# A change to a kernel

A Trainium2 kernel in raw Bass. Each change is traced through the code before it is run; then its result is given, and at the end why.

## The inputs

From the reference program:

~~~python
D_MODEL = 1024
BATCH = 1
SEQ = 512
DEPTH = 1
CHUNK = 64
Q_BLOCK = 128
EPS = 1e-6
POOL_WIDTH = D_MODEL // 4
POOL_WINDOWS = (2, 4, 8, 16)
POOL_GROUPS = len(POOL_WINDOWS)
POOL_GROUP = POOL_WIDTH // POOL_GROUPS
GLA_WIDTH = D_MODEL // 4
GLA_HEADS = 4
GLA_HEAD_DIM = GLA_WIDTH // GLA_HEADS
GLA_GATE_RANK = 16
GLA_TAU = 16.0
FOX_WIDTH = D_MODEL - POOL_WIDTH - GLA_WIDTH
FOX_HEAD_DIM = 64
FOX_HEADS = FOX_WIDTH // FOX_HEAD_DIM
D_FF = ((-(-8 * D_MODEL // 3)) + 255) // 256 * 256
IN_SIZES = (POOL_WIDTH,
            GLA_WIDTH, GLA_WIDTH, GLA_WIDTH, GLA_WIDTH,
            GLA_GATE_RANK,
            FOX_WIDTH, FOX_WIDTH, FOX_WIDTH,
            FOX_HEADS)
IN_WIDTH = sum(IN_SIZES)
MLA_HEADS = 8
MLA_NOPE = 64
MLA_ROPE = 32
MLA_V = 64
MLA_Q_RANK = 384
MLA_KV_RANK = 256
ROPE_BASE = 10000.0
MLA_WIDTH = MLA_HEADS * MLA_V
DSA_HEADS = 8
DSA_HEAD_DIM = 64
DSA_WIDTH = DSA_HEADS * DSA_HEAD_DIM
IDX_HEADS = 8
IDX_DIM = 32
TOPK_MAX = 256
REL_BUCKETS = 32
def setup_inputs(seed=0):
    out = dict(first_inputs(seed))
    for name, value in second_inputs(seed + 1).items():
        if name != "x":
            out[name + "_2"] = value
    return out
def setup_inputs(seed=0):
    import zlib
    import numpy as np
    out = dict(_drawn_inputs(seed))
    spreads = {}
    factors = {'ln1': 3.177,
     'b_a': 3.667,
     'gla_gn': 7.651,
     'ln2': 3.874,
     'norm_g_2': 4.293,
     'g_q_lat_2': 8.0,
     'g_kv_lat_2': 8.0}
    for name, (base, spread) in spreads.items():
        noise = np.random.default_rng([zlib.crc32(name.encode()), seed]).standard_normal(out[name].shape)
        drawn = base * np.exp(spread * noise) if base else spread * noise
        out[name] = __import__('jax').numpy.asarray(drawn.astype(out[name].dtype))
    for name, factor in factors.items():
        out[name] = (out[name] * factor).astype(out[name].dtype)
    return out
~~~

## The kernel

This version passes the check below. Parts that the changes do not touch are left out, as marked.

~~~python
from contextlib import ExitStack
import numpy as np
import concourse.bass as bass
from concourse import mybir
from concourse.alu_op_type import AluOpType as ALU
F32 = mybir.dt.float32
F32R = mybir.dt.float32r
BF16 = mybir.dt.bfloat16
ACT = mybir.ActivationFunctionType
AX = mybir.AxisListType.X
D = 1024
T = 512
# ... lines 13 to 21 stand in the diff
NTILES = 1296
BIG = 1.0e30
GONE = -3.0e38
REL = 640
NST, NW = 3, 4
RANKS = 3
LN_EXP = "natural_log_exp_and_others"
OFF = {1: 0, 2: 256, 3: 640}
O_POOL, O_GQ, O_GK, O_GV, O_GG, O_GA = 0, 256, 512, 768, 1024, 1280
O_FQ, O_FK, O_FV, O_FF = 1296, 1808, 2320, 2832
P_QL, P_CKV, P_KR, P_ZA = 0, 384, 640, 672
P_QB, P_KB, P_VB, P_ZB = 1184, 1696, 2208, 2720
P_QI, P_KI, P_WI, P_GA, P_GB = 3232, 3488, 3520, 3528, 4552
VEC = {}
_at = 0
for _name, _n in (("ln1", 8), ("ln2", 8), ("ln_f", 8), ("norm_g_2", 8), ("final_g_2", 8),
                  ("pool_scale", 2), ("b_a", 2), ("gla_gn", 2), ("g_q_lat_2", 3),
                  ("g_kv_lat_2", 2), ("b_f", 1)):
    VEC[_name] = (_at, _n)
    _at += _n
NVEC = _at
class Signal:
    def __init__(self, sem, by=1):
        self.sem, self.by, self.n, self.total, self.value = sem, by, 0, 0, {}
    def tick(self, *names):
        self.n += self.by
        for name in names:
            self.value[name] = self.n
        return self.sem, self.by
    def __call__(self, name=None):
        return self, name
    def start_over(self):
        self.total, self.n = self.n, 0
class Queue:
    def __init__(self, e, counting=False):
        self.e, self.counting, self.passed = e, counting, {}
    def wait_ge(self, *points):
        if self.counting:
            return
        need = {}
        for point in points:
            if point is None:
                continue
            signal, name = point
            value = signal.total if name is None else signal.value[name]
            if value > max(self.passed.get(id(signal), 0), need.get(id(signal), (0, 0))[1]):
                need[id(signal)] = signal, value
        for key, (signal, value) in need.items():
            self.passed[key] = value
            self.e.wait_ge(signal.sem, value)
class Counting:
    def skip(self, *args, **kw):
        return self
    matmul = transpose = activation = tensor_tensor = tensor_scalar = scalar_tensor_tensor = skip
    tensor_copy = tensor_reduce = tensor_tensor_scan = tensor_tensor_reduce = reciprocal = skip
    memset = preload_act_table_set = max = match_replace = dma_start = then_inc = skip
class Ring:
    def __init__(self, bufs):
        self.bufs, self.free, self.n = bufs, [None] * len(bufs), 0
    def ready(self, count=1):
        return all(self.free[(self.n + i) % len(self.bufs)] != "taken" for i in range(count))
    def take(self):
        i = self.n % len(self.bufs)
        self.n += 1
        free = self.free[i]
        assert free != "taken", "a buffer is taken before it was released"
        self.free[i] = "taken"
        return i, self.bufs[i], free
    def give(self, i, point):
        self.free[i] = point
def weave(main, side, per):
    due = 0.0
    live = True
    rates = per if isinstance(per, list) else [per]
    for n, _ in enumerate(main):
        due += rates[min(n, len(rates) - 1)]
        while live and due >= 1:
            due -= 1
            got = next(side, "end")
            live = got != "end"
# ... lines 102 to 111 left out
def cols(c0, n=128):
    return tuple(range(c0, c0 + n))
# ... lines 114 to 120 left out
def build(nc, wall, xT, vecs, wa, wp, relb, cf, cph, coh, cb, scratch, outT):
    plan = []
    ctx = ExitStack()
    with ctx:
        KB = 1024
        place = {"at": 16896}
        def at(name, shape, dt, off):
            return nc.alloc_sbuf_tensor_at(name, shape, dt, offset=off)
        def fixed(name, shape, dt=F32):
            size = int(np.prod(shape[1:])) * (2 if dt == BF16 else 4)
            t = at(name, shape, dt, place["at"])
            place["at"] += (size + 31) // 32 * 32
# ... lines 133 to 137 left out
        WH = fixed("WH", [128, NW, UT * 128], F32R)
        WL = fixed("WL", [128, NW, UT * 128], F32R)
        ident = fixed("ident", [128, 128])
        RT_at = place["at"]
        RT = fixed("RT", [128, T])
        bias_2 = at("bias_2", [128, 384], F32, RT_at)
        f_rows = at("f_rows", [24, T], F32, RT_at)
# ... lines 145 to 150 left out
        Rf_at = place["at"]
        Rf = fixed("Rf", [128, T])
        rtok = fixed("rtok", [128, 24])
        SS = at("SS", [128, 6, 512], F32, place["at"])
        acc0 = fixed("acc0", [128, T])
        acc1_at = place["at"]
        acc = [acc0, fixed("acc1", [128, T])]
        sq_at = [place["at"], place["at"] + 4 * T]
        sqb = [fixed("sq0", [128, T]), fixed("sq1", [128, T])]
        tmp_at = place["at"]
        tmpb = [fixed("tmp0", [128, T]), fixed("tmp1", [128, T])]
        tmp_r = [at(f"tmp{i}_r", [128, T], F32R, tmp_at + 4 * T * i) for i in range(2)]
# ... lines 163 to 166 left out
        w_sm = at("w_sm", [128, NK, 32], F32, acc1_at + KB)
        rbs = fixed("rbs", [32, 8])
        wa_sb = at("wa_sb", [128, 256], F32, Rf_at)
        wp_sb = at("wp_sb", [128, 2, 128], F32, Rf_at + KB)
        gmask = at("gmask", [128, 128], F32, acc1_at)
        gones = at("gones", [128, 128], F32, acc1_at + 512)
        R = (place["at"] + 511) // 512 * 512
        assert R + 94 * KB <= 229368, R + 94 * KB - 229368
        def sub(name, shape, dt, off):
            return at(name, shape, dt, R + int(off * KB))
# ... lines 177 to 222 left out
        c_p, c_u2 = at("c_p", [128, 256], F32, Rf_at), at("c_u2", [128, 256], F32, Rf_at + KB)
        c_u3 = at("c_u3", [128, 256], F32, RT_at)
# ... lines 225 to 238 left out
        sq0, sq1 = (at(f"sq{i}_late", [128, T], F32R, o) for i, o in enumerate(sq_at))
# ... lines 240 to 246 left out
        YAH = sub("YAH", [128, 4, T], F32R, 36)
        YAL = sub("YAL", [128, 4, T], F32R, 44)
        a_q = [sub(f"a_q{i}", [128, T], F32, 52 + 4 * i) for i in range(4)]
        a_k = [sub(f"a_k{i}", [128, T], F32, 54 + 4 * i) for i in range(4)]
        a_v = sub("a_v", [128, 4, T], F32, 68)
        a_half = [sub(f"a_h{i}", [128, T], F32, o) for i, o in enumerate((8, 10, 4, 6, 68, 70, 72, 74))]
        YBH = sub("YBH", [128, 4, T], F32R, 52)
        YBL = sub("YBL", [128, 4, T], F32R, 60)
        zb = [sub(f"zb{i}", [128, T], F32, 76 + 2 * i) for i in range(2)]
        Pc = [sub(f"Pc{i}", [128, T], F32, o) for i, o in enumerate((80, 82, 0))]
        g_late = [sub(f"g_late{i}", [128, T], F32, 80 + 2 * i) for i in range(4)]
        RQ = sub("RQ", [128, T], F32, 42)
        RK = sub("RK", [128, T], F32, 50)
        oh = sub("oh", [32, REL], F32, 36)
        brow = sub("brow", [8, REL], F32, 39)
        MGH = sub("MGH", [128, 8, T], F32R, 0)
        MGL = sub("MGL", [128, 8, T], F32R, 16)
        rows = nc.dram_tensor("rows", (8, REL), F32, kind="Internal").ap()
        bank = [ctx.enter_context(nc.psum_tensor(f"bank{i}", [128, 512], F32)) for i in range(8)]
        signals = []
        def signal(name, by=1):
            signals.append(Signal(ctx.enter_context(nc.semaphore(name)), by))
            return signals[-1]
        x_in = [signal(f"x_in{c}", 16) for c in range(NK)]
        w_in = [signal(f"w_in{k}", 16) for k in range(NST)]
        vecs_in, consts_in, rel_in = signal("vecs_in", 16), signal("consts_in", 16), signal("rel_in", 16)
        rows_in, stack_in = signal("rows_in", 16), [[signal(f"stack_in{i}{hl}", 16) for hl in range(2)] for i in range(2)]
        rope_in, row_out = signal("rope_in", 16), signal("row_out", 16)
        index_in = [signal(f"index_in{j}", 16) for j in range(2)]
        keys_in = signal("keys_in", 16)
        copies_out = [signal(f"copies_out{h}", 16) for h in range(8)]
        bias_in = [signal(f"bias_in{i}", 16) for i in range(2)]
        y_out, y_out_a = signal("y_out", 16), signal("y_out_a", 16)
        w_first = signal("w_first", 16)
        w_hi, w_low_v, w_low_g = signal("w_hi"), signal("w_low_v"), signal("w_low_g")
        fill = signal("fill")
        hi, low = signal("hi"), signal("low")
        square, square_v, total_v, total_g = signal("square"), signal("square_v"), signal("total_v"), signal("total_g")
        dense, sums = signal("dense"), signal("sums")
        norm_a, norm_v = signal("norm_a"), signal("norm_v")
        out_v, out_a = signal("out_v"), signal("out_a")
        tanh, silu = signal("tanh"), signal("silu")
        forget_p, forget_a, forget_v = signal("forget_p"), signal("forget_a"), signal("forget_v")
        stack_a, stack_v = signal("stack_a"), signal("stack_v")
        bstack_a, bstack_v = signal("bstack_a"), signal("bstack_v")
        bstack_in = [signal(f"bstack_in{i}", 16) for i in range(3)]
        gla_p, gla_a, gla_v = signal("gla_p"), signal("gla_a"), signal("gla_v")
        pool_p, pool_a, pool_v, pool_g = signal("pool_p"), signal("pool_a"), signal("pool_v"), signal("pool_g")
        logits, turned, mixed = signal("logits"), signal("turned"), signal("mixed")
        row_max, neg_max, exps, moved = signal("row_max"), signal("neg_max"), signal("exps"), signal("moved")
        inverse, share_v, share_a = signal("inverse"), signal("share_v"), signal("share_a")
        gated_v = signal("gated_v")
        gate_up, gate_up_g, merge = signal("gate_up"), signal("gate_up_g"), signal("merge")
        norm2_v, norm2_a = signal("norm2_v"), signal("norm2_a")
        w_neg, w_low_d = signal("w_neg"), [signal(f"w_low_d{i}", 16) for i in range(NW)]
        block_add = signal("block_add")
        block_hi, block_low = signal("block_hi"), signal("block_low")
        block_in, block_sum = [signal(f"block_in{i}", 16) for i in range(6)], [signal(f"block_sum{i}", 16) for i in range(4)]
        product_end, partial, corner = signal("product_end"), signal("partial"), signal("corner")
        istack_a, istack_v = signal("istack_a"), signal("istack_v")
        idx_p, idx_a, idx_v, topk = signal("idx_p"), signal("idx_a"), signal("idx_v"), signal("topk")
        masked = signal("masked")
        rope, row_p, row_a = signal("rope"), signal("row_p"), signal("row_a")
        last_a, last_v, last_g = signal("last_a"), signal("last_v"), signal("last_g")
        def vec(name, c):
            return V[:, VEC[name][0] + c:VEC[name][0] + c + 1]
        steps = []
        known = set()
        NU = NTILES // UT
        unit_low, unit_end, unit_at = {}, {}, {}
        slots = {"next": 0, "user": [None] * (2 * NW)}
        NUP = NU - 2 * (NPAIR - OLD_PAIRS)
        block_at, managed, line_up = {}, set(), []
        count = {"tile": 0, "split": 0, "unit": 0}
        now = {"low": w_low_v, "due": 0.0, "per": 0.0, "product": None, "ahead": NST, "look": 2}
        first, behind = [], []
        d_ring, s_ring, t_ring, y_ring = Ring(bank[0:2]), Ring(bank[2:4]), Ring(bank[4:6]), Ring(bank[6:8])
        sq_ring, tmp_ring = Ring(sqb), Ring(tmpb)
        def do(kind, **kw):
            steps.append((kind, kw))
        def slot(n, user):
            at_s = slots["next"] % (2 * NW)
            slots["next"] += n
            before = slots["user"][at_s:at_s + n]
            slots["user"][at_s:at_s + n] = [user] * n
            return at_s, before
        def split():
            u = count["split"]
            if u < NUP:
                count["split"] += 1
                unit_low[u] = now["low"] if now["low"] != "dma" else w_low_d[u % NW]
                line_until(("unit", u))
                do("split", u=u, ahead=now["ahead"], before=before_of[u])
        before_of = {}
        def line_until(item):
            if item[0] == "unit" and item[1] not in managed:
                unit_at[item[1]], before_of[item[1]] = slot(2, item)
                return
            while item not in block_at and (item[0] != "unit" or item[1] not in unit_at):
                got = line_up.pop(0)
                if got[0] == "unit":
                    unit_at[got[1]], before_of[got[1]] = slot(2, got)
                else:
                    block_at[got] = slot(1, ("block", got))
        def tile(what):
            t = count["tile"]
            count["tile"] += 1
            plan.append(what)
            while count["split"] <= min(t // UT + now["look"], NUP - 1) and count["split"] not in managed:
                split()
            return t
        def step_behind():
            for work in (first, behind):
                while work:
                    got = next(work[0], "end")
                    if got == "end":
                        work.pop(0)
                    elif got == "not yet":
                        break
                    else:
                        return
        def go_behind():
            now["due"] = now["due"] + now["per"] if first or behind else 0.0
            while now["due"] >= 1 and (first or behind):
                now["due"] -= 1
                step_behind()
        HALVES = {"h1": (HH, HL), "h2": (HH, HL), "h3": (HH, HL), "mix": (MH, ML), "lk": (LKH, LKL), "lq": (LQH, LQL),
                  "ya": (YAH, YAL), "yb": (YBH, YBL), "mg": (MGH, MGL)}
        def half_of(x, k):
            if x[:2] == "gu":
                if x in ("gu0", "gu3"):
                    return GA[:, k, 0, :], GA[:, k, 1, :]
                k = (k + 4) % 8 if x == "gu2" else k
                return HH[:, k, :], HL[:, k, :]
            xh, xl = HALVES[x]
            return xh[:, k, :], xl[:, k, :]
        def chunk_of(j):
            c = max(c for c in range(4) if CHUNKS[c] <= j)
            return f"gu{c}", j - CHUNKS[c]
        def product(name, mat, k0, column, x, n, out, x0=0, ring=None):
            ring = ring or d_ring
            i, b, free = ring.take()
            part = []
            for k in range(n):
                while (x, x0 + k) not in known:
                    yield "not yet"
                part.append((tile((mat, k0 + k, column)), k))
                if k % 2 == 1 or k == n - 1:
                    do("mm", name=name, tiles=part, n=n, x=x, x0=x0, b=b, free=free)
                    part = []
                    if k < n - 1:
                        go_behind()
                        yield
            now["product"] = name
            ring.give(i, out(b))
            yield
        def even():
            if count["tile"] % 2:
                t = tile((None, 0, ()))
                if t % UT == UT - 1:
                    unit_end[t // UT] = now["product"]
        def product_tok(name, mat, column, x, out):
            even()
            tiles = []
            for k in range(NK):
                tiles.append((tile((mat, k, column[:128])), k))
                tile((mat, k, column[128:]))
            for tb in range(4):
# ... lines 415 to 820 left out
        def make(g, name):
            line_until((g, name))
            do("w_block", g=g, name=name, before=block_at[g, name][1])
# ... lines 824 to 831 left out
        def group_at(g, period, at):
            if not OLD_PAIRS <= g < NPAIR:
                return
            o = open_of.setdefault(g, {})
            x = (period, at)
# ... lines 837 to 851 left out
            elif x == (-1, 9):
                make(g, "T2")
            elif x == (0, 0):
                do("partial", g=g, name="p", b=o["y"], dst=c_p)
                if g > OLD_PAIRS:
                    make(g, "T2")
            elif x == (0, 1):
                o["zi"], o["z"], free = s_ring.take()
                seven(g, "B22", "s4", o["z"][:, 0:256], True, free)
            elif x == (0, 2):
                make(g, "B21")
                seven(g, "T1", "s1", o["z"][:, 256:512], True)
            elif x == (0, 4):
                seven(g, "T2", "s2", o["y"][:, 0:256], False, partial((g, "p")))
            elif x == (0, 5):
                do("partial", g=g, name="u2", b=o["y"], dst=c_u2)
                make(g, "T4" if g < NPAIR - 1 else "T3")
                o["wi"], o["w"], free = t_ring.take()
                seven(g, "B21", "A12", o["w"][:, 0:256], True, free)
            elif x == (0, 6):
                make(g, "T3" if g < NPAIR - 1 else "T4")
                corner_of(g, "C11", o["w"], c_p)
                t_ring.give(o["wi"], corner((g, "C11")))
            elif x == (1, 0):
                seven(g, "T3", "s3", o["y"][:, 0:256], False, partial((g, "u2")))
            elif x == (1, 1):
                do("partial", g=g, name="u3", b=o["y"], dst=c_u3)
                y_ring.give(o["yi"], partial((g, "u3")))
                corner_of(g, "C22", o["z"], c_u3)
            elif x == (1, 3):
                seven(g, "T4", "A22", o["z"][:, 256:512], False, corner((g, "C22")))
            elif x == (1, 4):
                corner_of(g, "C21", o["z"], c_u2)
                s_ring.give(o["zi"], corner((g, "C21")))
                do("seven_tanh", g=g)
            elif x == (1, 5):
                do("seven_silu", g=g)
            elif x == (1, 6):
                do("seven_mult", g=g)
            elif x == ((2, 0) if g == LATE else (1, 7)):
                do("seven_hi", g=g)
            elif x == ((2, 1) if g == LATE else (1, 8)):
                do("seven_low", g=g)
                known.add(chunk_of(g))
        def step(g, at):
            for back in (-1, 0, 1, -2) if at == 1 else (2, 1, 0, -1, -2):
                group_at(g + back, -back, at)
        def down_rest(m):
            def out(b):
                do("add_x", name=("down", m, 3), m=m, b=b)
                i, sq, free = sq_ring.take()
                do("square_wide", m=m, s=sq, free=free)
                sq_ring.give(i, total_g(("n3", m)))
                add_square(("n3f", m), total_g, X[:, m, :], None, out_v(("down", m, 3)))
                halve_next("h3", m, dense(("down", 7, 2)))
                return out_v(("down", m, 3))
            return out
        nh = halves_normed()
        def down(c):
            n = CHUNKS[c + 1] - CHUNKS[c]
            gens = [product(("down", m, c), "w_down", CHUNKS[c], cols(128 * m), f"gu{c}", n,
                            down_rest(m) if c == 3 else add_x(("down", m, c), m)) for m in range(8)]
            if c > 1:
                for _ in range(n // 2):
                    yield next(gens[0])
                    yield next(gens[1])
            yield from chain(*gens)
        assert count["tile"] % UT == 0
        at_unit = count["tile"] // UT + 2 * OLD_PAIRS
        unit_of = {OLD_PAIRS + n: at_unit + i for i, n in enumerate(WITH_UNIT)}
        managed.update(at_unit + i for i in range(len(WITH_UNIT) + 5))
        line_up.append((OLD_PAIRS, "B11"))
        for g in range(OLD_PAIRS, NPAIR + 1):
            for of, name in ((g - 1, "T3"), (g, "B22"), (g, "T1"), (g - 1, "T4"), (g, "T2"), (g, "B21"), (g + 1, "B11")):
                if g == NPAIR and name == "T3":
                    line_up.extend(("unit", at_unit + len(WITH_UNIT) + i) for i in range(2))
                if OLD_PAIRS <= of < NPAIR:
                    line_up.append((of, name))
            if g in unit_of:
                line_up.append(("unit", unit_of[g]))
# ... lines 932 to 938 stand in the diff
            if j == 0:
                for _ in range(3):
                    next(gate_gen)
                ffn_norm(lambda: (next(up_gen), next(up_gen)))
                next(up_gen)
                left -= 6
                nh = halves_normed()
                now["low"], now["look"] = "dma", 3
            for gen in (gate_gen, up_gen):
                for _ in gen:
                    left -= 1
                    if left in FRONT:
                        group_at(OLD_PAIRS, *FRONT[left])
                    if left + 1 in SIDE:
                        next(nh, None)
                    step_pend()
        assert left == 0 and len(pend) == 2, (left, pend)
        run(nh)
        now["low"], now["look"] = w_low_v, 2
        group_at(OLD_PAIRS + 1, -2, 6)
        downs = chain(*(down(c) for c in range(4)))
        for g in range(OLD_PAIRS, NPAIR):
            for at in range(7):
                if g in unit_of and at == (5 if g == 6 else 2) or g == NPAIR - 1 and at in (2, 4):
                    split()
                step(g, at)
                step_pend()
            if g in unit_of:
                step(g, 7)
                next(downs)
                step(g, 8)
                next(downs)
                next(downs)
                next(downs)
            else:
                step(g, 7)
                step(g, 8)
        last = NPAIR - 1
        next(downs)
        next(downs)
        group_at(last, 1, 0)
        next(downs)
        group_at(last, 1, 1)
        split()
        next(downs)
        group_at(last, 1, 3)
        group_at(last, 1, 4)
        group_at(last, 1, 5)
        group_at(last, 1, 6)
        group_at(last, 1, 7)
        group_at(last, 1, 8)
        split()
        assert count["tile"] == UT * (at_unit + len(WITH_UNIT) + 1)
        sq_ring.free = [block_low((last, "T4"))] * 2
        tmp_ring.free = [block_low((last, "T4"))] * 2
        for _ in range(4):
            next(downs)
        split()
        assert not line_up, line_up
        do("gain_product")
        do("load_ln")
        now["low"], now["look"] = "dma", 3
        run(downs)
        now["look"] = 2
        now["low"] = w_low_v
        def norm3():
            norm("n3", acc[1], total_g(("n3", 7)), Rb, D, 1)
        def norm_first():
            norm("n3f", acc[0], total_g(("n3f", 7)), Rf, D)
            token_norm("n3t", "n3", Rb, 0)
        n3 = norm_a("n3")
        do("rel_in")
        e_ring = Ring([bank[6], bank[7], bank[0], bank[1]])
        e_ring.free = y_ring.free + d_ring.free
        later = []
        def put_off(name, out):
            def late(b):
                later.append(lambda: out(b))
                return out_v(name)
            return late
# ... lines 1019 to 1133 left out
        def mla_products(p):
            while not aq_ring.ready(2):
                yield "not yet"
            slots = [aq_ring.take() for _ in range(2)]
            def k_out(b):
                for hl in range(2):
                    do("mla_k", name=(f"uk{p}", hl), hl=hl, dst=a_k[slots[hl][0]], p=p, b=b, free=slots[hl][2])
                return out_v((f"uk{p}", 1))
            def q_out(hd, hl):
                def out(b):
                    do("mla_q", name=f"uq{hd}", dst=a_q[slots[hl][0]], b=b, free=slots[hl][2])
# ... lines 1145 to 1155 left out
            mla_in[p] = slots
        def mla_pair(p):
            slots = mla_in[p]
            z_i, z = gates[f"za{p}"]
            def begun(hl, i, u):
                if i == 3:
                    aq_ring.give(slots[hl][0], logits(u))
            return {"a": "mla", "p_no": p, "qk": [(a_q[s[0]], a_k[s[0]]) for s in slots], "begun": begun,
# ... lines 1164 to 1361 left out
        for g in range(OLD_PAIRS, NPAIR):
# ... lines 1363 to 1365 left out
        def used(user):
            if user is None:
                return None
            kind, u = user
            return product_end(u) if kind == "block" else dense(unit_end.get(u, ("unit", u)))
        def partial_free(g, name):
            if g == OLD_PAIRS:
                return []
            return [corner((g - 1, {"p": "C11", "u2": "C21", "u3": "C22"}[name]))]
        def wall_block(g, name):
            u, c = {"B11": (0, 0), "B22": (0, 512), "B12": (1, 0), "B21": (1, 512)}[name]
            return wall[NUP + 2 * (g - OLD_PAIRS) + u, :, c:c + 512]
        def place_of(g, name):
            return {"B11": 2, "T3": 2, "B21": 4}.get(name, 0) + g % 2
        def unit_parts(u):
            at_s = unit_at[u]
            if at_s + 2 <= 2 * NW:
                return [(slice(0, 1024), slice(512 * at_s, 512 * at_s + 1024))]
            return [(slice(0, 512), slice(512 * at_s, 512 * at_s + 512)), (slice(512, 1024), slice(0, 512))]
        WHS, WLS = (t[:, :, :].rearrange("p a n -> p (a n)") for t in (WH, WL))
        def block_of(t, at_s):
            return t[:, at_s // 2, 512 * (at_s % 2):512 * (at_s % 2) + 512]
# ... lines 1388 to 1391 left out
        def sync_program(q):
            e = q.e
            loads = [1]
            def load(u):
                while loads[0] <= min(u, NUP - 1):
                    n = loads[0]
                    loads[0] += 1
                    if n >= NST:
                        back = n - NST
                        q.wait_ge(w_hi(back) if unit_low[back] is w_low_d[back % NW] else split_low(back))
                    e.dma_start(WS[:, n % NST, :], wall[n]).then_inc(*w_in[n % NST].tick(n))
            for kind, s in steps:
# ... lines 1404 to 1423 left out
                elif kind == "b_load":
                    g, name = s["g"], s["name"]
                    i = place_of(g, name)
                    if g - 2 < OLD_PAIRS:
# ... lines 1428 to 1511 left out
        def tensor_program(q):
            e = q.e
            def weights(t, n=128):
                c = (512 * unit_at[t // UT] + (t % UT) * 128) % (2 * NW * 512)
# ... lines 1516 to 1518 left out
            for kind, s in steps:
# ... lines 1520 to 1536 left out
                elif kind == "mm_seven":
                    g, name, b = s["g"], s["name"], s["b"]
                    at_s = block_at[g, name][0]
                    xh, xl = NH[s["x"]]
                    q.wait_ge(*s["waits"], block_low((g, name)), low(("n2", s["x"])))
                    for k in range(4):
                        cs = slice(128 * k, 128 * k + 128)
                        wh, wl = block_of(WH, at_s)[:, cs], block_of(WL, at_s)[:, cs]
# ... lines 1545 to 1734 left out
        def scalar_program(q):
            e = q.e
            for kind, s in steps:
# ... lines 1738 to 1740 left out
                elif kind == "split" and s["u"] != RANKS:
                    u = s["u"]
                    q.wait_ge(landed(u), *(used(x) for x in s["before"]))
# ... lines 1744 to 1746 left out
                    if unit_low[u] is w_low_d[u % NW]:
# ... lines 1748 to 1883 left out
                elif kind == "w_block":
                    g, name = s["g"], s["name"]
                    at_s, i = block_at[g, name][0], place_of(g, name)
                    ready = block_in[i] if name[0] == "B" else block_sum[i] if name in ("T1", "T3") else block_add
                    q.wait_ge(ready((g, name)), *(used(x) for x in s["before"]))
                    e.activation(block_of(WH, at_s), SS[:, i, :], ACT.Copy).then_inc(*block_hi.tick((g, name)))
# ... lines 1890 to 1912 left out
                elif kind == "seven_hi":
                    g = s["g"]
                    c = int(chunk_of(g)[0][2:])
                    q.wait_ge(gate_up(g), dense(("down", 8 - 1, 1) if chunk_of(g) > ("gu2", 3) and c == 2 else ("down", 7, 0) if c == 3 else ("up", OLD_PAIRS - 1)))
# ... lines 1917 to 1986 left out
        def vector_program(q):
            e = q.e
            for kind, s in steps:
# ... lines 1990 to 2221 left out
                elif kind == "w_block":
                    g, name = s["g"], s["name"]
                    at_s, i = block_at[g, name][0], place_of(g, name)
# ... lines 2225 to 2230 left out
                    e.tensor_tensor(block_of(WL, at_s), SS[:, i, :], f32(block_of(WH, at_s)), ALU.subtract).then_inc(
                        *block_low.tick((g, name)))
                elif kind == "corner":
                    g, name, b = s["g"], s["name"], s["b"]
                    if name == "C11":
                        q.wait_ge(product_end((g, "B21")), partial((g, "p")),
                                  gate_up(g - 2) if g - 2 >= OLD_PAIRS else out_v(("up", g - 2)))
# ... lines 2238 to 2422 left out
        def gpsimd_program(q):
            e = q.e
            before = [None]
            def tick(signal, *names):
                before[0] = signal(names[0])
                return signal.tick(*names)
            for kind, s in steps:
                if kind == "start":
                    q.wait_ge(before[0])
                    e.memset(ones[:, :], 1.0).then_inc(*tick(fill, "ones"))
                    q.wait_ge(before[0])
                    e.tensor_copy(ones_r[:, :], ones[:, :]).then_inc(*tick(fill, "ones_r"))
                    q.wait_ge(before[0])
                    e.memset(eps[:, 0:1], EPS).then_inc(*tick(fill, "eps 1"))
                    q.wait_ge(before[0])
                    e.memset(eps[:, 1:2], EPS * EPS).then_inc(*tick(fill, "eps"))
                    q.wait_ge(before[0])
                    e.memset(wa_sb[:, :], 0.0).then_inc(*tick(fill, "ranks"))
                    q.wait_ge(before[0])
                    e.memset(g_S[:, :, :], 0.0).then_inc(*tick(fill, "g_S"))
                    q.wait_ge(before[0])
                    e.memset(g_at[:, :, :, :], 0.0).then_inc(*tick(fill, "g_at"))
                    q.wait_ge(before[0])
                    e.memset(fw3[fr, :], 1.0).then_inc(*tick(fill, "w3"))
                elif kind == "split":
                    u = s["u"]
                    if unit_low[u] is w_low_d[u % NW]:
                        for cs, at_c in unit_parts(u):
                            q.wait_ge(w_neg((u, cs.start)))
                            e.dma_start(WLS[:, at_c], wall[u, :, cs], accum_op=ALU.add).then_inc(
                                *w_low_d[u % NW].tick((u, cs.start), *([u] if cs.stop == 1024 else [])))
                    elif unit_low[u] is w_low_g:
                        for c in range(4):
                            cs = slice(256 * c, 256 * c + 256)
                            at_c = (512 * unit_at[u] + 256 * c) % (2 * NW * 512)
                            q.wait_ge(before[0], w_hi(u))
                            e.tensor_tensor(WLS[:, at_c:at_c + 256], WS[:, u % NST, cs], f32(WHS[:, at_c:at_c + 256]),
                                            ALU.subtract).then_inc(*tick(w_low_g, u if c == 3 else (u, c)))
                elif kind in ("stack_fill", "stack_fill_late"):
                    for i, hl in ((1, 1),) if kind == "stack_fill_late" else ((0, 0), (0, 1), (1, 0)):
                        o = 64 - 64 * hl
                        q.wait_ge(before[0], gla_p(("y", 1)) if (i, hl) == (1, 1) else pool_v("end"))
                        e.memset(f32(f_s2[i][hl][o:o + 64, :]), 0.0).then_inc(*tick(fill, ("zero q", i, hl)))
                        q.wait_ge(before[0])
                        e.memset(f32(f_m2[i][hl][o:o + 64, :]), 0.0).then_inc(*tick(fill, ("zero k", i, hl)))
                        q.wait_ge(before[0])
                        e.memset(f32(f_s2[i][hl][o:o + 6, :]), -1.0).then_inc(*tick(fill, ("minus", i, hl)))
                        q.wait_ge(before[0])
                        e.memset(f32(f_m2[i][hl][o:o + 6, :]), 1.0).then_inc(*tick(fill, ("stack", i, hl)))
                elif kind == "pool_sums":
                    for n, b in enumerate((p_u, *p_a)):
                        q.wait_ge(before[0])
                        e.memset(b[:, :, 0:16], 0.0).then_inc(*tick(pool_g, ("zero", n)))
                    src, w = p_u, 1
                    for step in range(4):
                        dst = p_a[step % 2]
                        own = slice(step // 2, 2)
                        for c in range(2):
                            cs, back = slice(16 + 256 * c, 272 + 256 * c), slice(16 + 256 * c - w, 272 + 256 * c - w)
                            q.wait_ge(before[0], out_v("pu1"), pool_g(("sum", step - 1)) if step else pool_g(("zero", 2)))
# ... lines 2483 to 2486 left out
                elif kind == "square_wide" or kind == "square" and s["line"] is total_g:
                    what, m = s["key"] if kind == "square" else ("n3", s["m"])
                    a = acc[1] if what in ("n3", "lk") else acc[0]
                    q.wait_ge(before[0], square(s["key"]) if kind == "square" else square_v(m))
                    if m == 0:
                        e.tensor_copy(a[:, :], s["s"][:, :]).then_inc(*tick(total_g, (what, m)))
                    else:
                        q.wait_ge(before[0], total_g((what, m - 1)))
# ... lines 2495 to 2501 left out
                elif kind == "ffn_silu":
                    jj = s["jj"]
                    a = fg[jj % 2]
                    q.wait_ge(before[0], silu(("ffn", jj)))
                    e.tensor_tensor(a[:, :], a[:, :], Rb[:, :], ALU.mult).then_inc(*tick(gate_up_g, jj))
                elif kind == "merge":
                    m, h = s["m"], s["q"]
                    q.wait_ge(before[0], out_v(("ogb", m)))
                    e.tensor_tensor(h[:, :], a_half[m][:, :], h[:, :], ALU.add).then_inc(*tick(merge, m))
                elif kind == "mask_bias":
                    hd, i = s["hd"], s["i"]
                    n = 128 * (i + 1)
                    q.wait_ge(before[0], bias_in[hd % 2](hd), topk(("mask", i)), s["free"])
                    e.tensor_tensor(s["dst"][:, :], s["t"][:, 512 - n:512], nmask[:, OFF[i]:OFF[i] + n], ALU.add).then_inc(
                        *tick(masked, (hd, i)))
                elif kind == "last_scale_g":
                    h, cs = s["h"], halves[s["h"]]
                    for m in s["ms"]:
                        q.wait_ge(before[0], norm_a(("n4 copy", h)), last_a(("weighted", m)))
# ... lines 2521 to 2584 left out
def kernel(**inputs):
# ... lines 2586 to 2620 left out
    for name, (at, n) in VEC.items():
        g = a[name].reshape(-1)
        if name == "b_f":
            v[32:40, at] = g
        else:
            v[:, at:at + n] = g.reshape(n, 128).T
# ... lines 2627 to 2638 left out
~~~

## The check

Each version is built for the chip and then run in the instruction-level simulator with its race detector on. The run must end, and the outputs must be finite and agree with the reference within bounds. A version can fail by a data race, a semaphore race, a deadlock, NaN or inf, wrong values, a read of memory that it has not written, or a refusal by the build. The simulator fills memory that was never written with NaN and refuses most reads of bytes that still belong to an earlier tile.

## Change 1, to the kernel above

~~~diff
--- before.py
+++ after.py
@@ -13,9 +13,9 @@
 NK = D // 128
 DFF = 2816
 NPAIR = DFF // 128
-OLD_PAIRS = 6
+OLD_PAIRS = 5
 CHUNKS = (0, 6, 10, 16, 22)
-WITH_UNIT = tuple(range(15))
+WITH_UNIT = tuple(range(1, 16))
 LATE = 14
 EPS = 1e-6
 UT = 8
@@ -932,7 +932,7 @@
         line_up.extend(("unit", at_unit + len(WITH_UNIT) + i) for i in range(2, 5))
         left = 8 * OLD_PAIRS
         FRONT = {14: (-2, 6), 13: (-1, 0), 11: (-1, 3), 10: (-1, 2), 8: (-1, 4), 4: (-1, 8), 2: (-1, 9), 0: (-1, 6)}
-        SIDE = set(range(42, 34, -1)) | set(range(33, 11, -2))
+        SIDE = {n for n in range(11, 35) if n > 26 or n % 4}
         for j in range(OLD_PAIRS):
             gate_gen = product(("gate", j), "w_gu", 0, cols(j * 128), "h2", NK, gate_out(j))
             up_gen = product(("up", j), "w_gu", 0, cols(DFF + j * 128), "h2", NK, up_out(j))
~~~

### Trace

1. Hunk 1: `OLD_PAIRS` 6→5, so pair 5 becomes a seven-product pair. This touches `NUP`, `wall` rows, the WH/WL slots, the SS places, GA block 5 and the `w_low_d` signals. `WITH_UNIT` becomes 1..15 and feeds `unit_of`. Hunk 2: `SIDE` changes where `next(nh, None)` is called.

2. Plan size. NU = 1296/8 = 162. NUP was 162-2·16 = 130 and is now 162-2·17 = 128. The old pairs lose one pair of 16 tiles, which is 2 units. Wall rows are 128 + 34 = 162. The count closes, provided the unseen host packing uses the same names.

3. `unit_of = {OLD_PAIRS + n: at_unit + i ...}` was 6+0..6+14 and is now 5+1..5+15, so the keys are again 6..20. Pair 5 has no unit and no `next(downs)`. Sixty calls in the loop, then 2+1+1 before the assert, give 64·2 = 128 tiles, or 16 units. This matches `UT * (at_unit + len(WITH_UNIT) + 1)`. Managed splits are 15 + 2 (g = 21, at 2 and 4) + 3 = 20, equal to `len(WITH_UNIT) + 5`.

4. Is `("gu0", 5)` known in time? It is added at (1, 8) of pair 5, in step(6, 8). `down(0)` is first advanced just before that and asks for k = 0,1. k = 2,3 comes after step(6, 8), and k = 4,5 follows on the third call. Known. `seven_hi` for g=5 takes the last branch, `dense(("up", 4))`, which exists. `corner` C11 for g = 5 and 6 uses `out_v(("up", 3))` and `("up", 4)`; g = 7 uses `gate_up(5)`. All names exist.

5. SIDE. `left` starts at 40 and is 34 after the six `next` calls. The new set is 27..34 (8) plus 11..26 without 12, 16, 20, 24 (12), 20 calls against 19 before. The last call falls at left = 10. `run(nh)` finishes any remainder. The bodies of `halves_normed` and of the first `b_load` waits are left out.

6. FRONT counts from the end. With look 3, the last unmanaged unit is split 32 tiles from the end (left about 16), before 14. So B11(5) starts at an even slot, as B11(6) did, with four slots fewer before it. Per pair there are 7 blocks.

7. Slot parity. Before, 16·7 = 112 block slots, so units after the managed part began at even slots. Now 17·7 = 119, odd, so every fourth later unit has `at_s` = 7 and straddles slots 7 and 0. In `slot`, `slots["user"][7:9]` leaves out slot 0 and the assignment grows the list to nine. Is a wait lost?

8. Inside the loop, unit g at p follows T3(g-1)..B11(g+1), so slot 0 held T3(g-1). Its split comes at 2, after T3's product at (1, 0) and `partial` u3 at (1, 1); for g=6 it comes at 5. The printed `before` names only p-8, so ordering rests on the partial's engine, which is left out. The former layout also crossed slot 7 (units step by 9 slots, 15 of them), with the same relative neighbours. The next unit at slot 0 waits for T3(g) in slot 1, whose product comes later in tensor order than unit g's tiles. TensorE matmuls complete in program order, as the Trainium skill's TensorE page states. That side closes.

9. Later units: at slot 7 `before` reads entries 7 and 8, both the unit four back once the cycle is running, which was also the holder of slot 0. The first such unit can miss T4(21) or B21(21). By then the scalar queue has passed the last pair's activation steps, which follow T4's result, if `seven_tanh` is scalar work as it appears.

10. Straddled reads and writes: `weights` takes its column modulo 4096. `unit_parts` gives two 512-column parts, and a 256-wide pair aligned by `even()` never crosses a 512 boundary. The gpsimd low path wraps `at_c`.

11. The DMA low path now meets straddled units under `now["low"] = "dma"`. Two DMAs raise one `w_low_d[u % NW]`, by 32 in all. The DMA page warns that an intermediate count names no particular DMA. The name `u` is given only when `cs.stop == 1024`, the full 32, so a wait on `u` is sound. A wait on `(u, 0)` by another engine would be a semaphore race; no printed line makes one, and TensorE's waits for the units' low halves are left out. The DMAs write disjoint halves, each after its own `w_neg`.

12. The SS place flips parity: B11(5) takes place 3 (sq1) where B11(6) took 2. Its release waits are left out; `g - 2 < OLD_PAIRS` covers g = 5 and 6 generically. End-of-run places depend on g = 21 and do not move.

13. Weighing: no counter or name breaks. The riskiest access is the straddled DMA low half; the line giving `u` only at `cs.stop == 1024` closes it for full waits. Remaining doubt lies in unseen waits for SS reuse and half-unit semaphores. The forecast is a pass.

Verdict before the run: it passes the check (chance of passing: 68 in 100).

### Result

The version failed with a data race.

~~~text
RaceCondition: Single-core race (core 0)
WRITE(WH_53) without proper synchronization with prior op READ(WH_53) which is PE instruction #3134, but this WRITE is only synchronized with PE instructions through #3132.
Prior Instruction I-9990 :  PE Matmult out=[dt.float32@bank2_set:[[512, 128], [1, 256]]] in=[dt.float32r@n_s41_155_set:[[1024, 128], [1, 256]], dt.float32r@WH_53_set:[[4096, 128], [1, 128]]] start_tensor_calc=False stop_tensor_calc=False tile_size=(128, 128) tile_position=(0, 0) 
Current Instruction I-1791 : ACT Activation out=[dt.float32r@WH_53_set:[[4096, 128], [1, 512]]] in=[dt.float32@WS_52_set+512:[[3072, 128], [1, 512]], 0, 1, 0] func=ActivationFunctionType.Copy  update:S[w_hi]++1
~~~

## Trying a fix

The ACT instruction copies columns 512:1024 of a staged unit (`WS_52_set+512`) into columns 0:512 of `WH_53`: the second part of a unit at slots 7 and 0. PE #3134 still reads slot 0; the write is ordered only through #3132. Step 7 raised the lost wait; steps 8 and 9 excused it. In `slot`, `slots["user"][7:9]` omits slot 0, then grows the list. With seventeen seven-product pairs, set by `OLD_PAIRS = 5`, the second unit placed before T3(21) follows T3(20) and B22(21) by eight slots. Its split waits for T3(20) only; the 256-wide read into `bank2` is therefore likely B22(21), which comes next on TensorE. Both lookup and recording must wrap. Correcting `slot` supplies every split's waits.

~~~diff
--- before.py
+++ after.py
@@ -328,6 +328,8 @@
             at_s = slots["next"] % (2 * NW)
             slots["next"] += n
-            before = slots["user"][at_s:at_s + n]
-            slots["user"][at_s:at_s + n] = [user] * n
+            places = [(at_s + i) % (2 * NW) for i in range(n)]
+            before = [slots["user"][i] for i in places]
+            for i in places:
+                slots["user"][i] = user
             return at_s, before
         def split():
~~~

Every split now waits for the users of both physical slots, and the list stays at eight entries. The added waits name products placed earlier in the step order: B22(21) at (0, 1) precedes the split before step(21, 4), and T3(g-1) precedes each loop split, so no cycle should arise. No space or semaphore is added. The remaining risk is a fault hidden so far in a left-out straddled low half or an SS reuse wait; a pass is more likely. Chance of passing: 77 in 100.

The patched version passed the check.

The pass confirms that wrapping both the lookup and the record in `slot` cures the fault; the patched version was not run on a chip. "Its split waits for T3(20) only" is inexact: `slots["user"][7:9]` also returned the stale ninth entry. The run did not test the loop's straddling units apart from the tail's, and no other printed line has this slice.

## Why change 1 failed

The rule comes from the code: a slot may be rewritten only after its last reader. Before the change the seven-product blocks were even in number and the tail units began at even slots, so no tail unit straddled. Loop units did straddle, but displaced T3(g-1), likely covered by other waits. A chip has the same missing wait between independent engines, so weights can be overwritten while TensorE reads them.

The trace in hindsight. Step 7 found the broken slice and asked "Is a wait lost?" Step 8 answered only for units inside the loop. Step 9 then dismissed the tail: "both the unit four back once the cycle is running", and "can miss T4(21) or B21(21)", excused by scalar order. No index was counted, though the printed `line_up` loop names the displaced blocks. B22(21) is issued at (0, 1), and the split comes at the second of `at in (2, 4)`. An activation that follows T4's result cannot protect it, since T4(21) runs later, at (1, 3). Step 11's straddled DMA units and step 13's "riskiest access" therefore looked away from the lost wait.

The starting slot is not printed as a number, so that the overwritten reader was B22(21) is inferred: the message names `n_s41` and the first 256 columns of `bank2`, and B22 is the product called with `"s4"` and `o["z"][:, 0:256]`. The odd shift of step 7 already required testing each tail unit at slot 7. The trace's counts in steps 2, 3 and 5 hold.

To carry over. When a change shifts positions in a ring of slots, list for every multi-slot entry that can wrap, tail entries included, the previous user of each slot it writes, and check that the bookkeeping slice wraps as the write does.
